# A change to a kernel

A Trainium2 kernel in Tile. Each change is traced through the code before it is run; then its result is given, and at the end why.

## The inputs

From the reference program:

~~~python
D_MODEL = 1024
BATCH = 1
SEQ = 512
DEPTH = 1
GLA_HEADS = 4
GLA_DK = 128
GLA_DV = 128
GLA_RANK = 16
GLA_TAU = 16.0
GLA_CHUNK = 64
CONV_CH = D_MODEL // 2
CONV_K = 3
SWA_Q_HEADS = 8
SWA_KV_HEADS = 2
SWA_HEAD_DIM = 64
SWA_WINDOW = 128
D_FF = 2816
FFN_CONV_K = 3
N_BRANCH = 3
EPS = 1e-6
MIX_SIZES = (
    GLA_HEADS * GLA_DK,
    GLA_HEADS * GLA_DK,
    GLA_HEADS * GLA_DV,
    GLA_HEADS * GLA_DV,
    GLA_RANK,
    CONV_CH,
    CONV_CH,
    CONV_CH,
    SWA_Q_HEADS * SWA_HEAD_DIM,
    SWA_KV_HEADS * SWA_HEAD_DIM,
    SWA_KV_HEADS * SWA_HEAD_DIM,
    N_BRANCH * D_MODEL,
)
D_IN_TOTAL = sum(MIX_SIZES)
N_META = 16
D_MIX = 2 * D_MODEL
HG_WIDTH = D_MIX // 2
HG_DK = 128
HG_HEADS = HG_WIDTH // 128
HG_DV = HG_WIDTH // HG_HEADS
HG_KEY = HG_HEADS * HG_DK
HG_CHUNK = 16
M2_WIDTH = D_MIX - HG_WIDTH
M2_HEADDIM = 64
M2_HEADS = M2_WIDTH // M2_HEADDIM
M2_STATE = 128
M2_GROUPS = 2
M2_HPG = M2_HEADS // M2_GROUPS
M2_GN = M2_GROUPS * M2_STATE
M2_CONV = 4
def setup_inputs(seed=0):
    out = dict(first_inputs(seed))
    for name, value in second_inputs(seed + 1).items():
        if name != "x":
            out[name + "_2"] = value
    return out
def setup_inputs(seed=0):
    import zlib
    import numpy as np
    out = dict(_drawn_inputs(seed))
    spreads = {}
    factors = {'gla_b_alpha': 8.0,
     'gla_norm_g': 7.108,
     'swa_sinks': 8.0,
     'g_ffn': 3.373,
     'hg_lb_logits_2': 8.0,
     'hg_norm_w_2': 3.248,
     'm2_conv_b_2': 3.42,
     'm2_d_2': 2.761,
     'ffn_conv_b_2': 4.798}
    for name, (base, spread) in spreads.items():
        noise = np.random.default_rng([zlib.crc32(name.encode()), seed]).standard_normal(out[name].shape)
        drawn = base * np.exp(spread * noise) if base else spread * noise
        out[name] = jnp.asarray(drawn.astype(out[name].dtype))
    for name, factor in factors.items():
        out[name] = (out[name] * factor).astype(out[name].dtype)
    return out
~~~

## The kernel

This version passes the check below. Parts that the changes do not touch are left out, as marked.

~~~python
from collections import deque
from contextlib import ExitStack
import numpy as np
import concourse.bass as bass
import concourse.tile as tile
from concourse import mybir
from concourse._compat import with_exitstack
F32 = mybir.dt.float32
F32R = mybir.dt.float32r
I32 = mybir.dt.int32
U32 = mybir.dt.uint32
AF = mybir.ActivationFunctionType
ALU = mybir.AluOpType
AX = mybir.AxisListType
PSUM = bass.MemoryType.PSUM
P = 128
D = 1024
T = 512
META = 16
L = T + META
PADL = T + 32
KD = D // P
# ... lines 23 to 27 left out
PAR_SPEC = [
# ... lines 29 to 38 left out
NPAR = _o
# ... lines 40 to 44 left out
class WStream:
    def __init__(self, nc, ap, raw, hl, ahead=2):
        self.nc, self.ap, self.raw, self.hl, self.ahead = nc, ap, raw, hl, ahead
# ... lines 48 to 61 left out
    def prep_to(self, c):
        while self.nprep <= min(c, NCH - 1):
# ... lines 64 to 66 left out
            h = self.hl.tile([P, 1024], F32R, tag="wh", name="wh")
            l = self.hl.tile([P, 1024], F32R, tag="wl", name="wl")
            for o, n in self.parts(i):
                e = slice(o, o + n)
                self.nc.scalar.copy(h[:, e], t[:, e])
# ... lines 72 to 85 left out
class Lane:
    def __init__(self):
        self.q = deque()
        self.cd = 0
    def add(self, gen, delay=0):
        if not self.q:
            self.cd = delay
        self.q.append(gen)
    def step(self):
        while self.q:
            try:
                self.cd += next(self.q[0]) or 1
                return
            except StopIteration:
                self.q.popleft()
    def tick(self, n=1):
        if self.q:
            self.cd -= n
            while self.q and self.cd <= 0:
                self.step()
class Builder:
    def __init__(self, ctx, tc, ins, out):
        self.tc, self.nc, self.ins, self.out = tc, tc.nc, ins, out
        nc = self.nc
        self.const = ctx.enter_context(tc.tile_pool(reuse_waits="tile", name="const", bufs=1))
        self.wraw = ctx.enter_context(tc.tile_pool(reuse_waits="tile", name="wraw", bufs=2))
        self.whl = ctx.enter_context(tc.tile_pool(reuse_waits="tile", name="whl", bufs=3))
        self.stat = ctx.enter_context(tc.tile_pool(reuse_waits="tile", name="stat", bufs=1))
# ... lines 114 to 120 stand in the diff
        return self.acc_p.tile([P, 512], F32, tag="acc", name="acc")
    def sm(self):
        return self.sm_p.tile([P, 512], F32, tag="sm", name="sm")
    def tt(self, out, a, b, op):
        self.nc.vector.tensor_tensor(out=out, in0=a, in1=b, op=op)
    def mul(self, out, a, b):
        self.tt(out, a, b, ALU.mult)
    def add(self, out, a, b):
        self.tt(out, a, b, ALU.add)
    def sub(self, out, a, b):
        self.tt(out, a, b, ALU.subtract)
    def stt(self, out, a, s, b, op0, op1):
        self.nc.vector.scalar_tensor_tensor(out=out, in0=a, scalar=s, in1=b, op0=op0, op1=op1)
    def ts(self, out, a, s1, op0, s2=None, op1=None):
        if op1 is None:
            self.nc.vector.tensor_scalar(out=out, in0=a, scalar1=s1, scalar2=None, op0=op0)
        else:
            self.nc.vector.tensor_scalar(out=out, in0=a, scalar1=s1, scalar2=s2, op0=op0, op1=op1)
    def act(self, out, a, func, scale=1.0, bias=None, accum=None):
        kw = {}
        if bias is not None:
            kw["bias"] = bias
        if accum is not None:
            kw["accum_out"] = accum
        self.nc.scalar.activation(out=out, in_=a, func=func, scale=scale, **kw)
    def mm(self, out, lhsT, rhs, start=True, stop=True):
        self.nc.tensor.matmul(out, lhsT, rhs, start=start, stop=stop)
    def tr(self, out, in_, n=P):
        self.nc.tensor.transpose(out, in_, self.ident[0:n, 0:n])
    def par(self, name, i, n=1):
        o, w = PAR_OFF[name]
        return self.par_t[:, o + i:o + i + n]
    def split(self, h, l, src, scale=None):
        self.act(h, src, AF.Copy, scale=1.0 if scale is None else scale)
        if scale is None:
            self.sub(l, src, h.bitcast(F32))
        else:
            self.stt(l, src, scale, h.bitcast(F32), ALU.mult, ALU.subtract)
    def tick(self, n=1):
        for lane in self.lanes:
            lane.tick(n)
    def flush(self, *lanes):
        ls = [self.lanes[i] for i in lanes]
        while any(l.q for l in ls):
            for l in ls:
                l.step()
    def until(self, test, *lanes):
        while not test():
            for i in lanes:
                self.lanes[i].step()
# ... lines 171 to 174 left out
    def norm(self, gen, delay=2):
# ... lines 176 to 180 left out
        self.lanes[2].add(run(), delay)
    def pass3(self, accs, segs, w, xh, xl, first, last):
        wh, wl = w
        for i, (a, x) in enumerate(((wh, xh), (wh, xl), (wl, xh))):
            for acc, (c0, n) in zip(accs, segs):
                self.mm(acc[:, 0:n], a, x[:, c0:c0 + n], start=first and i == 0, stop=last and i == 2)
    def room(self, n):
        if self.hold and sum(len(a) for _, a in self.pend) + n > 4:
            self.until(lambda: not self.hold, 2)
    def gemm(self, keys, X, segs, evac):
        self.room(len(segs))
        accs = [self.acc() for _ in segs]
        n = len(keys)
        for k, key in enumerate(keys):
# ... lines 195 to 198 left out
        self.pend.append((evac, accs))
        if not self.hold:
            self.run_evacs()
    def gemm16(self, w, gain, segs, groups, evac):
        self.nc.gpsimd.tensor_tensor(out=w, in0=w, in1=gain.unsqueeze(2).to_broadcast([P, KD, 32]), op=ALU.mult)
        accs = [self.sm() for _ in segs]
        for k in range(KD):
            q = slice(32 * (k % groups), 32 * (k % groups) + 32)
            for a, (c0, n) in zip(accs, segs):
                self.mm(a[q, 0:n], w[:, k, :], self.H[:, k, c0:c0 + n], start=k < groups, stop=k + groups >= KD)
            if k % groups == groups - 1:
                self.tick()
        self.pend.append((evac, accs))
        if not self.hold:
            self.run_evacs()
    def rsqrt(self, x, y, t):
        self.ts(y.bitcast(I32), x.bitcast(I32), -0.5, ALU.mult, 1597463007.0, ALU.add)
        for _ in range(3):
            self.stt(t, y, -0.5, y, ALU.mult, ALU.mult)
            self.mul(t, t, x)
            self.stt(y, t, 1.5, y, ALU.add, ALU.mult)
    def small(self, n, nm):
        return self.stat.tile([P, 5], F32, tag="s" + nm[-1], name="s" + nm, bufs=4 if nm[-1] == "y" else 2)[:, 0:n]
    def tok_sums(self, srcs):
        ps = self.sm()
        for j, s in enumerate(srcs):
            n = s.shape[-1]
            self.mm(ps[0:n, j:j + 1], s, self.ones[:, 0:1])
        return ps
    def rstd_of(self, ps, n, dim, nm, part=P):
        x, y, t = self.small(n, nm + "x"), self.small(n, nm + "y"), self.small(n, nm + "t")
        self.ts(x[0:part], ps[0:part, 0:n], 1.0 / dim, ALU.mult, EPS, ALU.add)
        self.rsqrt(x[0:part], y[0:part], t[0:part])
        return y
    def spread(self, cols, dst, pos=0):
        ps = self.sm()
        o = 0
        for c in cols:
            n = c.shape[0]
            self.mm(ps[:, o:o + n], c.to_broadcast([n, P]), self.ident[0:n, 0:n])
            o += n
        self.nc.scalar.copy(dst[:, pos:pos + o], ps[:, 0:o])
    def blocks(self, t, c0=0):
        return [t[:, c0 + b * P:c0 + (b + 1) * P] for b in range(4)]
    def setup(self):
        nc, c = self.nc, self.const
        self.H = c.tile([P, KD, L], F32, name="H")
# ... lines 246 to 254 stand in the diff
        self.W.load_to(0)
        for k in range(1, KD):
            nc.sync.dma_start(out=self.H[:, k, META:L], in_=self.ins["xT"][:, k])
            if k == 2:
                self.W.load_to(1)
        nc.gpsimd.dma_start(out=self.par_t[:, 8:NPAR], in_=self.ins["par"][:, 8:NPAR])
        nc.gpsimd.dma_start(out=cm, in_=self.ins["cm"])
        nc.gpsimd.dma_start(out=self.H[:, :, 0:META], in_=self.ins["metaT"])
# ... lines 263 to 273 left out
    def r_tile(self):
        return self.stat.tile([P, L], F32, tag="R", name="R", bufs=2)
    def swa(self, pool, sq, sk, svt):
        nc = self.nc
        half = [slice(0, 64), slice(64, 128)]
        for b in range(4):
# ... lines 280 to 284 left out
            for j in range(2):
                ps = [self.sm(), self.sm()]
                for i in range(2):
                    for g in range(2):
                        self.mm(ps[g][:, i * 256:i * 256 + nk], sq[2 * j + i][half[g], c], sk[half[g], k0:k0 + nk])
                for i in range(2):
                    for g in range(2):
                        t = 4 * g + 2 * j + i
                        self.stt(p[:, t, 0:nk], self.dist[:, d0:d0 + nk], -(2.0 ** -(t + 1)),
# ... lines 294 to 297 left out
            self.tt(m, m, self.par("sinks", 0, 8), ALU.max)
            self.ts(nm, m, -1.0, ALU.mult)
            self.add(es, nm, self.par("sinks", 0, 8))
            yield 3
            for t in range(8):
                self.act(p[:, t, 0:nk], p[:, t, 0:nk], AF.Exp, bias=nm[:, t:t + 1], accum=dn[:, t:t + 1])
            self.act(es, es, AF.Exp)
# ... lines 305 to 307 left out
            for t in range(8):
                self.ts(p[:, t, 0:nk], p[:, t, 0:nk], dn[:, t:t + 1], ALU.mult)
            yield 7
            pTs = []
            for s in range(nk // P):
                for g in range(2):
                    ps = self.sm()
# ... lines 315 to 320 left out
                    nc.scalar.copy(pT, ps)
                    pTs.append(pT)
                    yield 1
            yield 2
            po = self.sm()
            n = nk // P
            for t in range(4):
                for s in range(n):
                    blk = b if n == 1 else b - 1 + s
                    for g in range(2):
                        self.mm(po[half[g], t * P:(t + 1) * P], svt[:, blk, half[g]],
                                pTs[2 * s + g][:, t * P:(t + 1) * P], start=s == 0, stop=s == n - 1)
            self.split(self.BH["swa"][:, :, c], self.BL["swa"][:, :, c], po.rearrange("p (a b) -> p a b", a=4))
            yield 1
    def gla_head(self, pool, h, q, k, sgr):
# ... lines 336 to 339 left out
        ps = self.sm()
        self.mm(ps, self.wal[:, h * P:(h + 1) * P], self.GAt)
        a1, la, b = t2("a1"), t2("la"), t2("b")
        self.act(a1, ps, AF.Abs)
        self.act(a1, a1, AF.Exp, scale=-1.0)
        self.act(a1, a1, AF.Ln, bias=1.0)
        yield 4
        self.stt(la, ps, 0.0, a1, ALU.min, ALU.subtract)
        nc.vector.tensor_tensor_scan(out=b, data0=self.r64, data1=la, initial=0.0, op0=ALU.mult, op1=ALU.add)
        self.sub(c3(la), c3(b), c3(b)[:, :, 31:32].to_broadcast([P, 8, 64]))
        yield 3
        q1, k2 = t2("q1"), t2("k2")
        self.act(q1, la, AF.Exp, scale=1.0 / 16)
        self.act(k2, la, AF.Exp, scale=-1.0 / 16)
        self.sub(c3(a1), c3(b)[:, :, 63:64].to_broadcast([P, 8, 64]), c3(b))
# ... lines 355 to 358 left out
        self.act(k4, a1, AF.Exp, scale=1.0 / 16)
        self.act(q3, b, AF.Exp, scale=1.0 / 16)
# ... lines 361 to 369 left out
        ps = self.sm()
        for n in range(4):
            self.mm(ps[:, n * P:(n + 1) * P], k2[:, n * P:(n + 1) * P], q1[:, n * P:(n + 1) * P])
        for n in range(4):
            self.mm(ps[0:64, n * P + 64:(n + 1) * P], k4[:, n * P:n * P + 64], q3[:, n * P + 64:(n + 1) * P])
        h2 = lambda t, a: t.rearrange("p (n a c) -> p n a c", a=2, c=64)[:, :, a, :]
        self.mul(h2(k4, 0), h2(k4, 0), e2[:, :, 1:2].to_broadcast([P, 4, 64]))
        self.mul(h2(q3, 1), h2(q3, 1), e2[:, :, 0:1].to_broadcast([P, 4, 64]))
        at = self.attnT[h % 2]
        nc.vector.copy_predicated(at, self.le.bitcast(U32).unsqueeze(1).to_broadcast([P, 4, P]), a4(ps))
        yield 3
        ps = self.sm()
# ... lines 382 to 384 left out
        nc.scalar.copy(k4T, ps)
        yield 2
        S, pk = a4(t2("q1")), self.sm()
        for n in range(3):
            self.mm(pk[:, n * P:(n + 1) * P], k4T[:, n * P:(n + 1) * P], self.GVt[:, n, h * P:(h + 1) * P])
        nc.vector.tensor_copy(S[:, 0, :], pk[:, 0:P])
        for n in (1, 2):
            self.stt(S[:, n, :], S[:, n - 1, :], eb[:, n:n + 1], pk[:, n * P:(n + 1) * P], ALU.mult, ALU.add)
        yield 3
        po = self.sm()
# ... lines 395 to 407 left out
        ps = self.sm()
# ... lines 409 to 416 left out
    def token_rstd(self, accs, dim, R, pos, keep=None):
        ps = self.sm()
# ... lines 419 to 428 left out
    def block1(self):
# ... lines 430 to 451 left out
        R = self.r_tile()
# ... lines 453 to 456 left out
        with ExitStack() as s1:
            br = self.br = s1.enter_context(tc.tile_pool(reuse_waits="tile", name="br", bufs=1))
# ... lines 459 to 466 left out
            with ExitStack() as s2:
                gp = s2.enter_context(tc.tile_pool(reuse_waits="tile", name="gp", bufs=1))
# ... lines 469 to 480 left out
                with tc.tile_pool(reuse_waits="tile", name="sp", bufs=1) as sp:
                    self.dist = sp.tile([P, 256], F32, name="dist")
# ... lines 483 to 536 left out
                with tc.tile_pool(reuse_waits="tile", name="cp", bufs=1) as cp:
# ... lines 538 to 556 left out
            mp = s1.enter_context(tc.tile_pool(reuse_waits="tile", name="mp", bufs=1))
            MH = mp.tile([P, KD, T], F32R, name="MH")
            ML = mp.tile([P, KD, T], F32R, name="ML")
            for m in range(KD):
                gs = []
                for j in range(3):
                    g = mp.tile([P, T], F32, tag=f"g{j}", name=f"g{j}", bufs=2)
# ... lines 564 to 567 left out
                    gs.append(g)
                for j, (nm, wn) in enumerate((("gla", "w_gla_o"), ("conv", "w_conv_o"), ("swa", "w_swa_o"))):
                    def ev_b(a):
# ... lines 571 to 573 left out
                        if j == 2:
                            self.add(gs[2], gs[1], gs[2])
                            self.split(MH[:, m, :], ML[:, m, :], gs[2])
# ... lines 577 to 579 left out
            for m in range(KD):
                def ev_o(a, m=m):
                    h = H[:, m, META:L]
                    self.add(h, h, a[0])
                    self.split(XH[:, m, META:L], XL[:, m, META:L], h, self.par("g_ffn", m))
                    self.sumsq(sqa, m, h)
                self.gemm([("w_o", k, m * P) for k in range(KD)], lambda k: (MH[:, k, :], ML[:, k, :]), [(0, T)], ev_o)
        R = self.r_tile()
        self.norm(self.token_rstd([sqa], D, R, META), 6)
        sqh, sqg = self.sq_acc(), self.sq_acc()
        g1 = self.stat.tile([P, 8], F32, tag="g1", name="g1", bufs=1)
        nc.gpsimd.tensor_tensor(out=g1, in0=self.par("g_final", 0, 8), in1=self.par("norm1", 0, 8), op=ALU.mult)
        def after(m, h, _):
            self.split(XH[:, m, META:L], XL[:, m, META:L], h, g1[:, m:m + 1])
            self.sumsq(sqh, m, h)
            self.ts(h, h, self.par("g_final", m), ALU.mult)
            self.sumsq(sqg, m, h)
        self.ffn("w_up", "fcw", None, "w_down", R, after, True)
        return sqh, sqg
    def ffn(self, up, cw, cb, down, R, after, zero):
# ... lines 600 to 603 left out
        with tc.tile_pool(reuse_waits="tile", name="fp", bufs=1) as fp:
            FH = fp.tile([P, NFF, T], F32R, name="FH")
            FL = fp.tile([P, NFF, T], F32R, name="FL")
            for j in range(NFF):
                cs = []
                for i in range(2):
# ... lines 610 to 614 left out
                    def ev(a, i=i, f=f, u=u, c=c, cs=cs, j=j):
                        o = 2 if zero else 0
                        for ps, (c0, n) in zip(a, segs):
                            self.mul(u[:, o:o + n], ps[:, 0:n], R[:, c0:c0 + n])
                            o += n
                        w = lambda q: self.par(cw, 44 * q + f)
                        if cb is None:
                            self.act(c, u[:, 0:T], AF.Copy, scale=w(0))
                        else:
                            self.act(c, u[:, 0:T], AF.Identity, scale=w(0), bias=self.par(cb, f))
                        self.stt(c, u[:, 1:T + 1], w(1), c, ALU.mult, ALU.add)
                        self.stt(c, u[:, 2:T + 2], w(2), c, ALU.mult, ALU.add)
                        if i == 0:
                            self.act(c, c, AF.Silu)
                        else:
                            self.mul(c, cs[0], c)
                            self.split(FH[:, j, :], FL[:, j, :], c)
                    self.gemm([(up, k, f * P) for k in range(KD)],
                              lambda k: (Xb[0][:, k, :], Xb[1][:, k, :]), segs, ev)
                    cs.append(c)
            for m in range(KD):
                def ev_d(a):
                    parts = ((0, 256), (256, 256)) if m == KD - 1 and not zero else ((0, T),)
# ... lines 638 to 642 left out
    def ev_r(self, dst, accs, segs, R, scale=None, shift=0):
        for a, (c0, n) in zip(accs, segs):
            if scale is None:
                self.mul(dst[:, c0 + shift:c0 + shift + n], a[:, 0:n], R[:, c0:c0 + n])
            else:
                self.stt(dst[:, c0 + shift:c0 + shift + n], a[:, 0:n], scale, R[:, c0:c0 + n], ALU.mult, ALU.mult)
    def silu_half(self, x, t):
        self.act(t, x, AF.Tanh)
        self.stt(x, t, 1.0, x, ALU.add, ALU.mult)
    def meta_norm(self):
        nc, H, st = self.nc, self.H, self.stat
        for k in range(KD):
            self.split(self.XH[:, k, 0:META], self.XL[:, k, 0:META], H[:, k, 0:META], self.par("norm1", k))
            yield 1
        sq = st.tile([P, L], F32, tag="sqt", name="msq", bufs=1)[:, 0:KD * META].rearrange("p (k t) -> p k t", t=META)
# ... lines 658 to 662 left out
        ps = self.tok_sums([s])
# ... lines 664 to 666 left out
        self.spread([y[0:META, 0:1]], self.rmeta)
        yield 1
    def m2_tables(self, mp, dtp):
        nc = self.nc
        N5 = 5 * 16
        w = lambda nm: mp.tile([P, 5, 16], F32, name=nm)
        bc = lambda v: v.unsqueeze(1).to_broadcast([P, 5, 16])
        v, e, s, s2, p = w("dv"), w("de"), w("ds"), w("ds2"), w("dp")
        nc.gpsimd.memset(v, 0.0)
        ps = self.sm()
        for c in range(4):
            self.mm(ps[:, (c + 1) * 16:(c + 2) * 16], dtp[:, META + c * P:META + (c + 1) * P], self.four)
        self.mm(ps[0:16, 0:16], dtp[:, 0:META], self.four)
        p3 = ps[:, 0:N5].rearrange("p (c h) -> p c h", h=16)
        nc.vector.tensor_copy(v[:, 1:5, :], p3[:, 1:5, :])
        nc.vector.tensor_copy(v[0:16, 0, :], p3[0:16, 0, :])
        self.add(v, v, bc(self.par("dtb", 0, 16)))
        self.act(e, v, AF.Abs)
        self.act(e, e, AF.Exp, scale=-1.0)
        self.ts(s, e, 2.0, ALU.add)
# ... lines 687 to 690 left out
        self.ts(p, s2, 1.0 / 19, ALU.mult, 1.0 / 17, ALU.add)
        for k in (15, 13, 11, 9, 7, 5, 3, 1):
            self.mul(p, p, s2)
            self.ts(p, p, 1.0 / k, ALU.add)
        self.mul(p, p, s)
        self.ts(v, v, 0.0, ALU.max)
        self.dt = w("dt")
        self.stt(self.dt, p, 2.0, v, ALU.mult, ALU.add)
        a = mp.tile([P, 16], F32, name="aneg")
        self.act(a, self.par("alog", 0, 16), AF.Exp)
# ... lines 701 to 710 stand in the diff
        self.mm(ps[:, 0:16], self.le[0:16, :], self.da[0:16, 0, :])
        self.mm(ps[:, 144:208], self.ones, self.da[:, 1:5, :])
        self.mm(ps[:, 128:144], self.ones[0:16, :], self.da[0:16, 0, :])
        cum, tot = ps[:, 0:80], ps[:, 128:208]
        f2 = lambda t: t.rearrange("p c h -> p (c h)")
# ... lines 716 to 725 stand in the diff
        u = mp.tile([P, L + 3], F32, tag="mu", name="mu", bufs=2)
        c = mp.tile([P, L + 3], F32, tag="mc", name="mc", bufs=2)[:, 0:L]
        nc.gpsimd.memset(u[:, 0:3], 0.0)
        self.ev_r(u, accs, segs, R, shift=3)
        cw = lambda q: self.m2cw[:, 12 * q + j:12 * q + j + 1]
        self.act(c, u[:, 0:L], AF.Identity, scale=cw(0), bias=cw(4))
        for q in (1, 2, 3):
            self.stt(c, u[:, q:q + L], cw(q), c, ALU.mult, ALU.add)
        self.silu_half(c, u[:, 0:L])
        return c
    def to_tokens(self, c, dst):
        yield 1
        ps = self.sm()
        for b in range(4):
            self.tr(ps[:, b * P:(b + 1) * P], c[:, META + b * P:META + (b + 1) * P])
        self.nc.scalar.copy(dst[:, 1:5, :], ps.rearrange("p (a b) -> p a b", a=4))
        ps = self.sm()
        self.tr(ps[0:META, 0:P], c[:, 0:META])
        self.nc.scalar.copy(dst[0:META, 0, :], ps[0:META, 0:P])
        yield 1
    def m2_core(self, mp, g, C, btm, cbm, xtm):
        nc = self.nc
        S = mp.tile([P, 512], F32, name=f"S{g}")
        hs = slice(8 * g, 8 * g + 8)
        h3 = lambda t: t.rearrange("p (h d) -> p h d", d=64)
        dims = [(META, slice(0, META))] + [(P, slice(META + i * P, META + (i + 1) * P)) for i in range(4)]
        def prepare(c):
# ... lines 753 to 791 stand in the diff
            if c < 4:
                pu = self.sm()
                self.mm(pu, btm[0:n, c, :], xde[0:n])
# ... lines 795 to 802 stand in the diff
            if c == 0:
                nc.scalar.copy(S, pu)
            elif c < 4:
                self.mul(h3(S), h3(S), self.cd[:, c, hs].unsqueeze(2).to_broadcast([P, 8, 64]))
                self.add(S, S, pu)
            if c < 4:
                nxt = prepare(c + 1)
# ... lines 810 to 816 stand in the diff
            else:
                self.add(t[0:n], t[0:n], pd[0:n])
                nc.gpsimd.tensor_tensor(out=x, in0=x, in1=t[0:n], op=ALU.add)
        yield 3
        self.core_done[g] = True
    def hg_head(self, hp, h, f, hv, st, prev, back):
        nc = self.nc
# ... lines 824 to 836 left out
        self.sub(c3(bm), c3(B), c3(B)[:, :, 15:16].to_broadcast([P, 17, 32]))
        yield 2
        Qm, Km = self.h0.tile([P, PADL], F32, tag="ha", name="Qm", bufs=1), bm
        st["a"] = True
        self.act(Qm, bm, AF.Exp)
        self.act(Km, bm, AF.Exp, scale=-1.0)
        F = hp.tile([P, 72], F32, tag="hF", name="hF", bufs=2)
# ... lines 844 to 846 left out
        tot = F[:, 50:55]
# ... lines 848 to 850 left out
        self.sub(el, Bl, Bm)
# ... lines 852 to 856 left out
        nc.vector.tensor_copy(tot[:, 0:1], cs[:, 0:1])
        nc.vector.tensor_copy(tot[:, 1:5], b4(cs[:, 1:17])[:, :, 3])
        self.sub(fq, cs, Bl)
        self.add(fq, fq, Bm)
        self.sub(fk[:, 0:1], tot[:, 0:1], fq[:, 0:1])
        self.sub(b4(fk[:, 1:17]), tot[:, 1:5].unsqueeze(2).to_broadcast([P, 4, 4]), b4(fq[:, 1:17]))
        self.act(F[:, 0:55], F[:, 0:55], AF.Exp)
        self.act(G, G, AF.Exp)
# ... lines 865 to 872 left out
        bc = lambda t, m, w: t.unsqueeze(2).to_broadcast([P, m, w])
# ... lines 874 to 881 left out
        self.mul(v4(Q64), hw(Qm, 1), lq2.unsqueeze(3).to_broadcast([P, 4, 2, 32]))
        self.mul(v4(K64), hw(Km, 0), lk2.unsqueeze(3).to_broadcast([P, 4, 2, 32]))
# ... lines 884 to 886 left out
        ps = self.sm()
        p3 = ps.rearrange("p (a b) -> p a b", a=4)
        at, at0 = self.hat, self.hat0
        for i in range(4):
            self.mm(p3[:, i, :], sc(Km, i), sc(Qm, i))
        for i in range(4):
            for g in range(2):
                self.mm(p3[64 * g:64 * g + 32, i, 64 * g + 32:64 * g + 64], K32[:, 2 * i + g, :], Q32[:, 2 * i + g, :])
        for i in range(4):
            for g in range(2):
                self.mm(p3[32 * g:32 * g + 32, i, 64:128], K64[:, 2 * i + g, :],
                        Q64[:, 2 * i:2 * i + 2, :].rearrange("p a b -> p (a b)"))
        ps0 = self.sm()
        self.mm(ps0[0:32, 0:32], Km[:, 0:32], Qm[:, 0:32])
# ... lines 901 to 903 left out
        nc.vector.copy_predicated(at, self.le.bitcast(U32).unsqueeze(1).to_broadcast([P, 4, P]), p3)
        nc.vector.copy_predicated(at0[0:32, 0:32], self.le[0:32, 0:32].bitcast(U32), ps0[0:32, 0:32])
# ... lines 906 to 908 left out
        def to_tok(src, dst):
            ps = self.sm()
            for i in range(4):
                self.tr(ps[:, i * P:(i + 1) * P], sc(src, i))
            nc.scalar.copy(dst[:, 1:5, :], ps.rearrange("p (a b) -> p a b", a=4))
            ps = self.sm()
            self.tr(ps[0:32, 0:P], src[:, 0:32])
            nc.scalar.copy(dst[0:32, 0, :], ps[0:32, 0:P])
# ... lines 917 to 922 left out
        back.add(self.hg_back(hp, h, at, at0, Q1, kt, vt, tot, st), 3)
        yield 1
    def hg_back(self, hp, h, at, at0, Q1, kt, vt, tot, st):
        nc = self.nc
        sc = lambda t, i: t[:, 32 + i * P:32 + (i + 1) * P]
        bc = lambda t, m, w: t.unsqueeze(2).to_broadcast([P, m, w])
        pk = self.sm()
        S = hp.tile([P, 4, P], F32, tag="hS", name="hS", bufs=1)
        for i in range(4):
            self.mm(pk[:, i * P:(i + 1) * P], kt[:, i, :], vt[:, i, :])
        for i in range(4):
            if i == 0:
                nc.vector.tensor_copy(S[:, 0, :], pk[:, 0:P])
            else:
                self.stt(S[:, i, :], S[:, i - 1, :], tot[:, i:i + 1], pk[:, i * P:(i + 1) * P], ALU.mult, ALU.add)
        yield 4
        po, po0 = self.sm(), self.sm()
        for i in range(5):
            o = po0[:, 0:P] if i == 0 else po[:, (i - 1) * P:i * P]
            self.mm(o, at0 if i == 0 else at[:, i - 1, :], vt[:, i, :], start=True, stop=i == 0)
            if i:
                self.mm(o, sc(Q1, i - 1), S[:, i - 1, :], start=False, stop=True)
# ... lines 945 to 954 left out
        self.ts(on0, po0[:, 0:P], r[:, 0:1], ALU.mult)
        yield 11
        ps, ps0 = self.sm(), self.sm()
        for i in range(4):
            self.tr(ps[:, i * P:(i + 1) * P], on[:, i * P:(i + 1) * P])
        self.tr(ps0[:, 0:P], on0)
        oT = self.hoT[h]
        self.act(oT[:, 2:], ps, AF.Copy, scale=self.par("hg_w", h))
        self.act(oT[:, 0:2], ps0[:, 30:32], AF.Copy, scale=self.par("hg_w", h))
        st["o"] = True
        yield 1
    def block2(self, sqh, sqg):
# ... lines 967 to 973 stand in the diff
            x, y, t = (st.tile([P, 8], F32, name="q" + i) for i in "xyt")
            r1, r3 = y[:, 0:4], y[:, 4:8]
            self.ts(x[:, 0:4], s1[:, 0:4], 1.0 / D, ALU.mult, EPS, ALU.add)
            self.ts(t[:, 0:4], x[:, 0:4], EPS, ALU.mult)
            self.stt(x[:, 4:8], s2[:, 0:4], 1.0 / D, t[:, 0:4], ALU.mult, ALU.add)
            self.rsqrt(x, y, t)
# ... lines 980 to 987 stand in the diff
        self.norm(norm2(), 10)
        segs = [(0, 264), (264, 264)]
        segq = [(META - 2, 256), (META + 254, 258)]
        X = self.X()
        WI = lambda c: [("w_in_2", k, c) for k in range(KD)]
        with ExitStack() as sy:
            yp = sy.enter_context(tc.tile_pool(reuse_waits="tile", name="yp", bufs=1))
            self.m2cw = yp.tile([P, 60], F32, name="m2cws")
            self.ts(self.m2cw, self.par("m2cw", 0, 60), 0.5, ALU.mult)
# ... lines 997 to 1003 left out
            s0x = sy.enter_context(ExitStack())
            h0 = self.h0 = s0x.enter_context(tc.tile_pool(reuse_waits="tile", name="h0", bufs=1))
# ... lines 1006 to 1008 left out
            l0, l1 = self.par("lb", 0, 8), self.par("lb", 8, 8)
            self.tt(lm, l0, l1, ALU.max)
            self.sub(le2[:, 0:8], l0, lm)
            self.sub(le2[:, 8:16], l1, lm)
            self.act(le2, le2, AF.Exp)
            self.add(lm, le2[:, 0:8], le2[:, 8:16])
            nc.vector.reciprocal(lm, lm)
            self.mul(lb, le2[:, 0:8], lm)
            self.ts(lm, lb, -0.5, ALU.mult, 0.5, ALU.add)
            self.add(lb, lb, lm)
            with tc.tile_pool(reuse_waits="tile", name="m2", bufs=1) as mp:
# ... lines 1020 to 1025 stand in the diff
                wdt = mp.tile([P, 512], F32, tag="xde", name="wdt")[:, 0:32 * KD].rearrange("p (k c) -> p k c", k=KD)
                nc.sync.dma_start(out=wdt, in_=self.ins["wdt"])
                def bc_gen(g, tb):
                    Bt, C, cbm = tb[0], Cs[g], cbms[g]
                    yield from self.to_tokens(Bt, btms[g])
                    yield 8
                    nc.scalar.copy(C, tb[1])
                    yield 2
                    ps = self.sm()
                    for i in range(4):
                        s = slice(META + i * P, META + (i + 1) * P)
                        self.mm(ps[:, i * P:(i + 1) * P], Bt[:, s], C[:, s])
                    self.mul(cbm[:, 1:5, :], ps.rearrange("p (a b) -> p a b", a=4),
                             self.le.unsqueeze(1).to_broadcast([P, 4, P]))
                    ps = self.sm()
                    self.mm(ps[0:META, 0:META], Bt[:, 0:META], C[:, 0:META])
                    self.mul(cbm[0:META, 0, 0:META], ps[0:META, 0:META], self.le[0:META, 0:META])
                    yield 1
                def proj_bc(g):
                    tb = []
                    self.gemm(WI(MB + g * P), X, segs, lambda a: tb.append(self.m2_conv(mp, a, segs, R, 8 + g)))
                    self.gemm(WI(MC + g * P), X, segs, lambda a: tb.append(self.m2_conv(mp, a, segs, R, 10 + g)))
                    self.until(lambda: not self.hold, 2)
                    self.lanes[0].add(bc_gen(g, tb), 3)
                def proj_x(j):
                    t = []
                    self.gemm(WI(MX + j * P), X, segs, lambda a: t.append(self.m2_conv(mp, a, segs, R, j)))
                    self.lanes[1].add(self.to_tokens(t[0], xtm[:, :, j * P:(j + 1) * P]), 10)
                    if j % 4 == 3:
# ... lines 1055 to 1057 left out
                            yield 1
                        self.lanes[1].add(mark())
                        def core():
                            while not self.x_done[g]:
                                yield 1
                            yield from self.m2_core(mp, g, Cs[g], btms[g], cbms[g], xtm)
                        self.lanes[0].add(core())
                self.x_done = [False, False]
# ... lines 1066 to 1072 stand in the diff
                proj_bc(1)
                for j in range(4, 8):
                    proj_x(j)
                yzs = []
                sqas = {}
                def z_gen(j):
                    z, g = yzs[j], j // 4
                    while not self.core_done[g]:
# ... lines 1081 to 1083 left out
                    ps, ps0 = self.sm(), self.sm()
                    for i in range(4):
                        self.tr(ps[:, i * P:(i + 1) * P], xtm[:, i + 1, j * P:(j + 1) * P])
                    self.tr(ps0[:, 0:P], xtm[:, 0, j * P:(j + 1) * P])
                    self.mul(z[:, 2:], z[:, 2:], ps)
                    self.mul(z[:, 0:2], z[:, 0:2], ps0[:, META - 2:META])
                    self.sumsq_w(sqas[g], j % 4, z, W2)
                    yield 2
                    if j % 4 == 3:
                        yield 4
                        Rg = self.r_tile()
                        yield from self.rms_spread(sqas[g], 512, Rg, 0)
                        yield 2
                        for jj in range(4 * g, 4 * g + 4):
                            zz = yzs[jj]
                            self.mul(zz, zz, Rg[:, 0:W2])
                            self.split(YH[8 + jj], YL[8 + jj], zz, self.par("m2w", jj))
                            yield 2
                for j in range(8):
                    def ev_z(a, j=j):
                        tag, bufs = (("mu", 2), ("mu", 2), ("mc", 2), ("mc", 2), ("z", 1))[j % 5]
                        z = mp.tile([P, L + 3], F32, tag=tag, name="z", bufs=bufs)[:, 0:W2]
                        yzs.append(z)
                        self.ev_r(z, a, segq, R, 0.5, shift=2 - META)
# ... lines 1108 to 1110 left out
                    self.lanes[1].add(z_gen(j), 4)
                hq = {}
                def ev_f(h):
                    def ev(a):
                        if h:
                            self.until(lambda: sts[h - 1]["a"], 0, 2)
                        hq["f"] = f = h0.tile([P, PADL], F32, tag="ha", name="hf", bufs=1)
                        self.ev_r(f, a, segs, R, 0.5, shift=16)
                        self.act(f[:, 16:], f[:, 16:], AF.Tanh)
                        self.ts(f[:, 16:], f[:, 16:], self.lm[:, h:h + 1], ALU.mult, self.lb[:, h:h + 1], ALU.add)
                    return ev
                def ev_q(h, s):
                    def ev(a):
                        if h:
                            self.until(lambda: sts[h - 1]["qd"], 0, 2)
                        hq["q"] = q = h0.tile([P, PADL], F32, tag="hq", name="hq", bufs=1)
                        nc.gpsimd.memset(q[:, 0:30], 0.0)
                        th = st.tile([P, L], F32, tag="sqt", name="hth", bufs=1)[:, 0:W2]
                        self.ev_r(q, a, segq, R, 0.5, shift=16)
# ... lines 1130 to 1134 left out
                sts.append(s0)
                self.gemm(WI(HF), X, segs, ev_f(0))
                self.gemm(WI(HQ), X, segq, ev_q(0, s0))
                def ev_v(h, s):
                    def ev(a):
# ... lines 1140 to 1143 left out
                        self.ev_r(v, a, segs, R, shift=16)
# ... lines 1145 to 1148 left out
                self.flush(0, 1)
            yq = sy.enter_context(tc.tile_pool(reuse_waits="tile", name="yq", bufs=1))
            for i in range(8):
                y_tiles(yq, i)
            with tc.tile_pool(reuse_waits="tile", name="hp", bufs=1) as hp:
# ... lines 1154 to 1164 left out
                def gate(h):
                    def ev_g(a):
# ... lines 1167 to 1170 left out
                        self.ev_r(g, a, segq, R, 0.5, shift=2 - META)
                        self.silu_half(g, th)
                        def fin():
# ... lines 1174 to 1177 left out
                            self.split(YH[h], YL[h], g)
                            sts[h]["g"] = True
                            yield 1
                        self.lanes[1].add(fin())
                    self.gemm(WI(HG + h * P), X, segq, ev_g)
                for h in range(8):
                    if h:
                        s = dict.fromkeys(("q", "v", "o", "a", "qd", "vd", "rd", "g"), False)
                        sts.append(s)
                        self.gemm(WI(HF + h * P), X, segs, ev_f(h))
                        self.gemm(WI(HQ + h * P), X, segq, ev_q(h, s))
                    s = sts[h]
# ... lines 1190 to 1195 stand in the diff
                        self.hold = False
                        self.run_evacs()
                        gate(0)
# ... lines 1199 to 1204 stand in the diff
                        h = H[:, m, META - 2:L]
                        for ps, (c0, n) in zip(a, [(0, 256), (256, 258)]):
                            self.add(h[:, c0:c0 + n], h[:, c0:c0 + n], ps[:, 0:n])
                        self.split(XH[:, m, META - 2:L], XL[:, m, META - 2:L], h, self.par("norm2", m))
                        self.sumsq_w(sqa, m, h, W2)
                    return ev
                def y_k(i):
# ... lines 1212 to 1215 left out
                for m in range(KD):
                    self.gemm([("w_out_2", k, m * P) for k in ks], y_k,
                              [(0, 256), (256, 258)], ev_o(m))
                self.flush(0, 2, 1)
        R = self.r_tile()
        self.norm(self.rms_spread(sqa, D, R, META - 2), 6)
# ... lines 1222 to 1224 left out
        def turn(m):
            if m % 4 == 0:
                tiles[:] = [self.sm() for _ in range(4)]
            for b in range(4):
                self.tr(tiles[b][:, (m % 4) * P:(m % 4 + 1) * P], H[:, m, META + b * P:META + (b + 1) * P])
            if m == 3:
                for b in range(4):
                    nc.scalar.copy(H[:, b, META:L], tiles[b])
            yield 1
        x0 = self.small(4, "x")
        def sums():
            ps = self.acc()
            for b in range(4):
                self.mm(ps[:, b:b + 1], sqa[:, b * P:(b + 1) * P], self.ones[:, 0:1])
            self.ts(x0, ps[:, 0:4], 1.0 / D, ALU.mult, EPS, ALU.add)
            yield 1
        def after(m, h, o):
            if m < KD - 1:
# ... lines 1243 to 1245 left out
            self.ts(h, h, self.par("fin", m), ALU.mult)
            if m == KD - 2:
                self.lanes[1].add(sums(), 10)
            if m < KD - 1 or o:
                self.lanes[0].add(turn(m), 5)
        self.ffn("ffn_w_up_2", "fcw2", "fcb2", "ffn_w_down_2", R, after, False)
        ps = self.acc()
        for b in range(4):
            self.mm(ps[:, b:b + 1], sq7[:, b * P:(b + 1) * P], self.ones[:, 0:1])
        self.flush(0, 1)
        x, y, t = self.small(4, "fx"), self.small(4, "fy"), self.small(4, "ft")
        self.stt(x, ps[:, 0:4], 1.0 / D, x0, ALU.mult, ALU.add)
        self.rsqrt(x, y, t)
        for b in range(4):
            o = self.out[b * P:(b + 1) * P, :]
            lo, hi = H[:, b, META:L], H[:, 4 + b, META:L]
            self.ts(lo, lo, y[:, b:b + 1], ALU.mult)
            nc.sync.dma_start(out=o[:, 0:T], in_=lo)
            self.act(hi, tiles[b], AF.Copy, scale=y[:, b:b + 1])
# ... lines 1265 to 1272 left out
    def rms_spread(self, acc, dim, R, pos):
        cols = [acc[:, 2 + b * P:2 + (b + 1) * P] for b in range(4)]
        ps = self.tok_sums(cols)
        ps2 = self.tok_sums([acc[:, 0:2]])
        r = self.rstd_of(ps, 4, dim, "n")
        r2 = self.rstd_of(ps2, 1, dim, "m", 2)
        yield 6
        self.spread([r[:, b:b + 1] for b in range(4)], R, pos + 2)
        self.spread([r2[0:2, 0:1]], R, pos)
def np_consts():
# ... lines 1283 to 1290 stand in the diff
    r32 = np.broadcast_to((np.arange(PADL) % 32 != 0), (P, PADL)).astype(np.float32)
    r4 = np.broadcast_to(((np.arange(17) + 3) % 4 != 0) & (np.arange(17) > 0), (P, 17)).astype(np.float32)
    return cm, dist, r64, r32, r4
def fm(v):
    v = np.asarray(v).reshape(-1, P)
    return v.T
def host_inputs(a, rec):
    A = {k: np.asarray(v) for k, v in a.items()}
    cm, dist, r64, r32, r4 = np_consts()
    rep = lambda v: np.broadcast_to(np.asarray(v).reshape(1, -1), (P, np.size(v)))
    par = {
# ... lines 1302 to 1309 left out
    for n, w in PAR_SPEC:
        assert par[n].shape == (P, w), (n, par[n].shape)
    par = np.concatenate([par[n] for n, _ in PAR_SPEC], 1).astype(np.float32, copy=False)
    wts = np.zeros((NCH, P, 1024), np.float32)
    i64 = np.arange(64)
    for i, (name, k, c) in enumerate(rec):
        w = A[name][0]
        if name == "w_swa_o":
            rows = np.concatenate([k * 64 + i64, (4 + k) * 64 + i64])
            t = w[rows, c:c + P]
        elif isinstance(c, tuple) and c[0] == "sq":
            cols = np.concatenate([SQ + c[1] * 64 + i64, SQ + (4 + c[1]) * 64 + i64])
# ... lines 1322 to 1326 left out
    xT = np.ascontiguousarray(A["x"][0].T.reshape(KD, P, T).transpose(1, 0, 2))
    mT = np.ascontiguousarray(A["meta_tokens_2"].T.reshape(KD, P, META).transpose(1, 0, 2))
    w16 = {}
    for n, (name, c) in {"wga": ("w_in", GA), "wdt": ("w_in_2", MDT)}.items():
        w16[n] = np.zeros((P, KD, 32), np.float32)
        w16[n][:, :, :16] = A[name][0][:, c:c + 16].reshape(KD, P, 16).transpose(1, 0, 2)
    wal = np.zeros((P, T), np.float32)
    for q in range(3):
        wal[32 * q:32 * q + 16] = A["gla_w_alpha"][0]
    wal[96] = A["gla_b_alpha"]
# ... lines 1337 to 1343 stand in the diff
def kernel_body(ctx: ExitStack, tc: tile.TileContext, ins, out):
    b = Builder(ctx, tc, ins, out)
    b.setup()
    b.block2(*b.block1())
    return b.W.rec
def kernel(**inputs):
    import concourse.bacc as _bacc
# ... lines 1351 to 1360 left out
~~~

## The check

Each version is built for the chip and then run in the instruction-level simulator with its race detector on. The run must end, and the outputs must be finite and agree with the reference within bounds. A version can fail by a data race, a semaphore race, a deadlock, NaN or inf, wrong values, a read of memory that it has not written, or a refusal by the build. The simulator fills memory that was never written with NaN and refuses most reads of bytes that still belong to an earlier tile. Tile gives a tile its slot at its first write; tiles of one tag take their slots in the order in which the code first writes them, while other ready work may be reordered; a deadlock over slots is found when the kernel is built.

## Change 1, to the kernel above

~~~diff
--- before.py
+++ after.py
@@ -114,7 +114,7 @@
         self.acc_p = ctx.enter_context(tc.tile_pool(reuse_waits="tile", name="accp", bufs=4, space=PSUM))
         self.sm_p = ctx.enter_context(tc.tile_pool(reuse_waits="tile", name="smp", bufs=4, space=PSUM))
         self.W = WStream(nc, ins["wts"], self.wraw, self.whl)
-        self.lanes = [Lane() for _ in range(3)]
+        self.lanes = [Lane() for _ in range(4)]
         self.hold = False
         self.pend = []
     def acc(self):
@@ -246,9 +246,9 @@
         self.XH = c.tile([P, KD, L], F32R, name="XH")
         self.XL = c.tile([P, KD, L], F32R, name="XL")
         self.par_t = c.tile([P, NPAR], F32, name="par_t")
-        cm = c.tile([P, 4 * P + 16], F32, name="cm")
-        self.four = cm[:, 4 * P:]
-        self.ident, self.le, self.gt, self.ones = (cm[:, i * P:(i + 1) * P] for i in range(4))
+        cm = c.tile([P, 3 * P + 16], F32, name="cm")
+        self.four = cm[:, 3 * P:]
+        self.ident, self.le, self.ones = (cm[:, i * P:(i + 1) * P] for i in range(3))
         nc.scalar.preload_act_table_set("exp_and_others")
         nc.sync.dma_start(out=self.H[:, 0, META:L], in_=self.ins["xT"][:, 0])
         nc.scalar.dma_start(out=self.par_t[:, 0:8], in_=self.ins["par"][:, 0:8])
@@ -701,10 +701,6 @@
         self.ts(a, a, -1.0, ALU.mult)
         self.da = w("da")
         self.mul(self.da, self.dt, bc(a))
-        self.dah, self.dal = (mp.tile([P, 5, 16], F32R, name=f"da{i}") for i in "hl")
-        self.gtr = mp.tile([P, P], F32R, name="gtr")
-        nc.scalar.copy(self.gtr, self.gt)
-        self.split(self.dah, self.dal, self.da)
         yield 12
         ps = self.sm()
         self.mm(ps[:, 16:80], self.le, self.da[:, 1:5, :])
@@ -716,10 +712,19 @@
         self.ei, self.cd, self.dte = w("ei"), w("cd"), w("dte")
         self.act(f2(self.ei), cum, AF.Exp)
         self.act(f2(self.cd), tot, AF.Exp)
-        nc.vector.tensor_copy(f2(v), cum)
-        self.sub(f2(self.dte), tot, f2(v))
+        self.ncum = w("ncum")
+        self.ts(f2(self.ncum), cum, -1.0, ALU.mult)
+        self.add(f2(self.dte), tot, f2(self.ncum))
         self.act(self.dte, self.dte, AF.Exp)
         self.mul(self.dte, self.dte, self.dt)
+        ct = mp.tile([P, 8, P], F32, tag="seg", name="ct", bufs=2)
+        ps, ps0 = self.sm(), self.sm()
+        for c in range(4):
+            self.mm(ps[0:16, c * P:(c + 1) * P], self.da[:, c + 1, :], self.le)
+        self.mm(ps0[0:16, 0:P], self.da[0:16, 0, :], self.le[0:16, :])
+        nc.scalar.copy(ct[0:16, 1:5, :], ps[0:16].rearrange("p (a b) -> p a b", a=4))
+        nc.scalar.copy(ct[0:16, 0, :], ps0[0:16, 0:P])
+        nc.gpsimd.dma_start(out=self.cumd.rearrange("c h t -> h c t"), in_=ct[0:16, 0:5, :])
         yield 2
     def m2_conv(self, mp, accs, segs, R, j):
         nc = self.nc
@@ -753,39 +758,24 @@
             n = dims[c][0]
             x = xtm[0:n, c, 512 * g:512 * g + 512]
             b64 = lambda t: t[0:n, c, hs].unsqueeze(2).to_broadcast([n, 8, 64])
-            srs, xde = [], None
-            for hh in range(2):
-                h0 = 8 * g + 4 * hh
-                sr = []
-                for i, da in enumerate((self.dah, self.dal)):
-                    t = mp.tile([P, 4, P], F32R, tag=f"sr{i}", name="sr", bufs=2)
-                    da = da[0:n, c, h0:h0 + 4].bitcast(F32).unsqueeze(2).to_broadcast([n, 4, n])
-                    nc.gpsimd.tensor_tensor(out=t[0:n, :, 0:n], in1=da, op=ALU.mult,
-                                            in0=self.le[0:n, 0:n].unsqueeze(1).to_broadcast([n, 4, n]))
-                    sr.append(t)
-                srs.append(sr)
+            seg, xde = mp.tile([P, 8, P], F32, tag="seg", name="seg", bufs=2), None
+            nc.gpsimd.dma_start(out=seg, in_=self.cumd[c, hs, :].unsqueeze(0).to_broadcast([P, 8, P]))
             xdt = mp.tile([P, 512], F32, tag="xdt", name="xdt", bufs=2)
             self.mul(h3(xdt[0:n]), h3(x), b64(self.dt))
             if c < 4:
                 xde = mp.tile([P, 512], F32, tag="xde", name="xde", bufs=1)
                 self.mul(h3(xde[0:n]), h3(x), b64(self.dte))
-            return srs, xdt, xde
+            return seg, xdt, xde
         nxt = prepare(0)
         yield 4
         for c in range(5):
             n, tok = dims[c]
-            srs, xdt, xde = nxt
+            seg, xdt, xde = nxt
             x = xtm[0:n, c, 512 * g:512 * g + 512]
             b64 = lambda t: t[0:n, c, hs].unsqueeze(2).to_broadcast([n, 8, 64])
-            Ls = []
-            for hh in range(2):
-                ps = self.sm()
-                p3 = ps[:, 0:4 * n].rearrange("p (h i) -> p h i", i=n)
-                for i, t in enumerate(srs[hh]):
-                    self.mm(p3[0:n], self.gtr[0:n, 0:n], t[0:n, :, 0:n], start=i == 0, stop=i == 1)
-                Lm = mp.tile([P, 4, P], F32, tag="Lm", name="Lm", bufs=2)
-                self.act(Lm[0:n, :, 0:n], p3[0:n], AF.Exp)
-                Ls.append(Lm)
+            Lm = seg[0:n, :, 0:n]
+            for h in range(8):
+                self.act(Lm[:, h, :], Lm[:, h, :], AF.Exp, bias=self.ncum[0:n, c, 8 * g + h:8 * g + h + 1])
             if c:
                 po = self.sm()
                 self.mm(po[0:n], C[:, tok], S)
@@ -795,8 +785,7 @@
             md = self.par("m2d", 8 * g, 8)[0:n].unsqueeze(2).to_broadcast([n, 8, 64])
             nc.gpsimd.tensor_tensor(out=h3(x), in0=h3(x), in1=md, op=ALU.mult)
             yield 2
-            for hh in range(2):
-                self.mul(Ls[hh][0:n, :, 0:n], Ls[hh][0:n, :, 0:n], cbm[0:n, c, 0:n].unsqueeze(1).to_broadcast([n, 4, n]))
+            self.stt(Lm, Lm, 1.0, cbm[0:n, c, 0:n].unsqueeze(1).to_broadcast([n, 8, n]), ALU.min, ALU.mult)
             if c:
                 t = mp.tile([P, 512], F32, tag="yt", name="yt", bufs=1)
                 self.mul(h3(t[0:n]), h3(po[0:n]), b64(self.ei))
@@ -810,7 +799,7 @@
             yield 5
             pd = self.sm()
             for h in range(8):
-                self.mm(pd[0:n, 64 * h:64 * h + 64], Ls[h // 4][0:n, h % 4, 0:n], xdt[0:n, 64 * h:64 * h + 64])
+                self.mm(pd[0:n, 64 * h:64 * h + 64], Lm[:, h, :], xdt[0:n, 64 * h:64 * h + 64])
             yield 1
             if c == 0:
                 self.add(x, pd[0:n], x)
@@ -967,7 +956,7 @@
         nc, tc, st = self.nc, self.tc, self.stat
         H, XH, XL = self.H, self.XH, self.XL
         W2 = T + 2
-        R, R1 = self.r_tile(), self.r_tile()
+        R = self.r_tile()
         def norm2():
             s1 = self.tok_sums(self.blocks(sqh))
             s2 = self.tok_sums(self.blocks(sqg))
@@ -980,8 +969,11 @@
             yield 6
             self.spread([r3[:, b:b + 1] for b in range(4)], R, META)
             nc.vector.tensor_copy(R[:, 0:META], self.rmeta)
-            self.spread([r1[:, b:b + 1] for b in range(4)], R1, META)
+            self.r1 = r1
         def resid():
+            R1 = self.r_tile()
+            self.spread([self.r1[:, b:b + 1] for b in range(4)], R1, META)
+            yield 8
             for k in range(KD):
                 self.mul(H[:, k, META:L], H[:, k, META:L], R1[:, META:L])
                 yield 6
@@ -1020,6 +1012,8 @@
                 xtm = mp.tile([P, 5, D], F32, name="xtm")
                 nc.gpsimd.memset(xtm[:, 0, :], 0.0)
                 Cs = [mp.tile([P, L], F32, name=f"mC{g}") for g in range(2)]
+                dp = sy.enter_context(tc.tile_pool(reuse_waits="tile", name="dp", bufs=1, space=bass.MemoryType.DRAM))
+                self.cumd = dp.tile([5, 16, P], F32, name="cumd")
                 btms = [mp.tile([P, 5, P], F32, name=f"btm{g}") for g in range(2)]
                 cbms = [mp.tile([P, 5, P], F32, name=f"cbm{g}") for g in range(2)]
                 self.core_done = [False, False]
@@ -1066,7 +1060,6 @@
                 proj_bc(0)
                 dtp = mp.tile([P, L + 3], F32, tag="mu", name="dtp", bufs=2)[:, 0:L]
                 self.gemm16(wdt, self.par("norm1", 0, KD), segs, 4, lambda a: self.ev_r(dtp, a, segs, R))
-                self.lanes[2].add(resid())
                 self.lanes[0].add(self.m2_tables(mp, dtp))
                 for j in range(4):
                     proj_x(j)
@@ -1190,6 +1183,8 @@
                     self.hoT[h] = hp.tile([P, W2], F32, tag="hoT", name="hoT", bufs=2)
                     self.lanes[0].add(self.hg_head(hp, h, hq["f"], hq, s, sts[h - 1] if h else None, self.lanes[2]),
                                       2 if h else 0)
+                    if h == 1:
+                        self.lanes[3].add(resid(), 4)
                     if h:
                         self.gemm(WI(HI + h * P), X, segs, ev_v(h, s))
                     else:
@@ -1199,6 +1194,7 @@
                     if h > 1:
                         gate(h - 1)
                 gate(7)
+                self.flush(3)
                 sqa = st.tile([P, L], F32, tag="sqa", name="sqa", bufs=2)
                 def ev_o(m):
                     def ev(a):
@@ -1283,8 +1279,7 @@
     i = np.arange(P)
     ident = np.eye(P)
     le = (i[:, None] <= i[None, :])
-    gt = (i[:, None] > i[None, :])
-    cm = np.concatenate([ident, le, gt, np.ones((P, P)), i[:, None] % 32 == i[:16]], 1).astype(np.float32)
+    cm = np.concatenate([ident, le, np.ones((P, P)), i[:, None] % 32 == i[:16]], 1).astype(np.float32)
     dist = P + i[:, None] - np.arange(256)[None, :]
     dist = np.where((dist >= 0) & (dist < P), dist, 1e30).astype(np.float32)
     r64 = np.broadcast_to((np.arange(T) % 64 != 0), (P, T)).astype(np.float32)
@@ -1337,7 +1332,7 @@
     return {"xT": xT, "metaT": mT, "par": np.ascontiguousarray(par), "cm": cm, "dist": dist, "r64": r64,
             "r32": r32, "r4": r4, "wal": wal, "wts": wts, **w16}
 IN_SHAPES = {
-    "xT": (P, KD, T), "metaT": (P, KD, META), "par": (P, NPAR), "cm": (P, 4 * P + 16), "dist": (P, 256),
+    "xT": (P, KD, T), "metaT": (P, KD, META), "par": (P, NPAR), "cm": (P, 3 * P + 16), "dist": (P, 256),
     "r64": (P, T), "r32": (P, PADL), "r4": (P, 17), "wal": (P, T), "wts": (NCH, P, 1024), "wga": (P, KD, 32), "wdt": (P, KD, 32),
 }
 @with_exitstack
~~~

### Trace

1. The hunks, in order.
 - `self.lanes` grows from 3 to 4.
 - `cm` loses the `gt` block: width 4P+16 becomes 3P+16, `four` moves to column 3P, and `ones` moves to block 2.
 - `m2_tables` drops `dah`, `dal` and `gtr`. It adds `ncum`, a `ct` tile (tag `seg`, bufs 2), two `sm` banks and a DMA into DRAM tile `cumd`.
 - `m2_core` drops tags `sr0`, `sr1` and `Lm`. It adds `seg` [P,8,P] filled by DMA, eight Exp activations with bias, a fused min/mult, and new `pd` operands.
 - `block2` moves `R1` into `resid` and keeps `self.r1`.
 - DRAM pool `dp` and `cumd` [5,16,P] are new.
 - `resid` moves from lane 2 to lane 3, added at h == 1, with `self.flush(3)` after `gate(7)`.
 - `np_consts` and `IN_SHAPES` follow `cm`.

2. Constants. The host concatenates ident, le, ones and a 16-wide block: 128·3+16 = 400 columns. The tile and `IN_SHAPES` are both 3·128+16 = 400. `range(3)` gives ident 0:128, le 128:256 and ones 256:384, with `four` at 384:400. No printed line of the new version reads `gt`. The left-out lines cannot be examined for it.

3. Who writes `ct`? For c = 0..3, `ps[0:16, c*P:(c+1)*P]` is da[:, c+1, :] transposed times `le`: K=128, M=16, N=128. Element [h,i] is the sum of da[j,h] over j ≤ i, which is the cumulative sum at token i. The four writes cover columns 0:512 of one bank. `ps0[0:16, 0:P]` uses da[0:16,0,:] and le[0:16,:], with K=16, giving all 128 columns; columns past 15 repeat the total. Every matmul starts its own group and none accumulates later, so clearing a bank's bits harms nothing. ScalarE copies fill `ct[0:16, 1:5]` and `ct[0:16, 0]`. The DMA reads `ct[0:16, 0:5, :]`, exactly the written set.

4. Who writes `cumd`? The destination view h c t is [16,5,128], matching the source, and each of the 5·16·128 elements is named once. The reader takes `cumd[c, hs, :]` for c 0..4 and hs 0:8 or 8:16, all written. DMAs on one queue are not ordered by the queue, as the Trainium skill states in DMA: Bandwidth & Descriptors, so a completion wait is needed between the store and the load. `cumd` is a pool tile, and read-after-write on tiles is tracked from access history with semaphores generated. The order in code also holds: `m2_tables` is queued on lane 0 before any `core()`, and a lane runs its generators one after another.

5. `ncum`. `cum` is ps[:, 0:80]. Columns 0:16 come from le[0:16,:] with K=16, M=128, so all 128 rows are written; columns 16:80 come from the other matmul. `ncum` is −cum, and `dte` = tot + ncum has one PSUM input and one SBUF input, which VectorE allows. This equals the old tot − cum.

6. Is the decay right? On partition j, the loaded row holds cum_i along the free axis and the bias is −cum_j, giving exp(cum_i − cum_j). The old path, gt contracted with le·da, gave the sum of da over k with j < k ≤ i, the same quantity for i ≥ j. The bias index `8*g + h` reaches 15 at g=1, h=7, inside 16. At c=0, n=16, and the slice is seg[0:16,:,0:16]; at c=4, n=128 and the slice is the whole tile. The DMA fills all of seg in both cases.

7. What of i < j? da is negative, so cum_i − cum_j is positive and may be large; with 128 tokens the exponent could exceed 88 and Exp would give +inf. The old path gave exp(0) there. The next reader is `self.stt(Lm, Lm, 1.0, cbm..., ALU.min, ALU.mult)`: min(inf, 1) = 1, then times cbm, which was multiplied by `le` and is 0 there. Thus 1·0 = 0 and no NaN forms. No other reader sees the value before the min, since `pd` follows it. Valid entries are at most 1, so the min changes only rounding above 1. Whether the exponent overflows rests on `alog` and `dtb`, whose draws are not printed. An inf would be temporary; the output remains finite.

8. Precision. Subtracting two fp32 sums of perhaps a few hundred leaves an absolute error near 1e-5 or 1e-4, a relative error of that size in the decay. This is small, though larger than before.

9. Slots of tag `seg`. First writes go ct, seg(0), seg(1), and so on. In trip c, `prepare(c + 1)` makes the next seg while Lm of trip c is still awaited by `pd`: two live, two slots. For g=0, seg(0) takes the free slot, and seg(1) takes ct's after its DMA. At trip 1, seg(2) needs seg(0), whose last reader is `pd` of trip 0, earlier in code. The last trip prepares nothing. For g=1, the core follows on the same lane, so the same count holds and no cycle forms.

10. Matmul operands. `Lm[:, h, :]` is [n,n] F32 and xdt [n,64] F32, output pd[0:n, 64 columns]. For c=0, K=M=16. `seg` and `ncum` are both F32. Growth: seg takes 2·4096 = 8192 bytes, against 8192 for sr plus 4096 for Lm plus the split tiles removed. Space falls.

11. Tag `R`, bufs 2. Before, R and R1 were both alive early. Now R lives through the gates, and Rg(0) and Rg(1) follow each other in the other slot. Their readers are in lane 1, flushed by `self.flush(0, 1)` before the `hp` loop. R1 is written later, at h ≥ 1, and read until `flush(3)`. The final R comes after that. At most two are alive at each step.

12. `resid` on H. It reads `self.r1`, part of the uniquely named `qy` tile, set long before in `norm2`. It scales H[:, k, META:L] for eight k. `ev_o` adds the output projection into H, and `self.flush(3)` drains lane 3 before the first `w_out_2` gemm. No printed line reads H between the old and new place. The value is unchanged, only later.

13. Extra `sm` bank in lane 3. `spread` takes one bank and copies it out in the same step. hg_back may hold `po` and `po0` across a yield; hg_head's `ps`, `ps0` are read by the copy_predicated lines, with 901-903 left out. A fifth holder would need a yield between those, and no printed line shows one. In `m2_tables`, the two new banks are likewise consumed in one step.

14. Pool nesting. `dp` enters `sy` inside the `m2` block and outlives it, but it is a DRAM pool and `mp` is SBUF, so their address ranges do not stack on each other. `cumd` stays alive past its last read.

15. Weighing. The riskiest new accesses are the broadcast load of `cumd`, closed by dependency tracking on the pool tile, and the unmasked Exp, closed by the min before the masked product. A remaining doubt is an intermediate inf. The forecast is that the build succeeds and the values agree.

Verdict before the run: it passes the check (chance of passing: 77 in 100).

### Result

The version produced NaN or inf.

~~~text
NonfiniteError: dt.float32@seg_7016_set+256:[[1024, 128], [1, 128]]_acted has 1837 nonfinite elements, 11.212158203125%
~~~

## Trying a fix

Step 7 found the overflow but excused the inf as temporary. The check refuses it at `Exp`: `seg_7016`, row 1024, offset 256, is `Lm[:, 2, :]`; 1837 of 16384 outputs (11.2 percent) are nonfinite above the masked diagonal, before `ALU.min` acts. The exponent must be capped first.

~~~diff
--- before.py
+++ after.py
@@ -775,6 +775,7 @@
             b64 = lambda t: t[0:n, c, hs].unsqueeze(2).to_broadcast([n, 8, 64])
             Lm = seg[0:n, :, 0:n]
-            for h in range(8):
-                self.act(Lm[:, h, :], Lm[:, h, :], AF.Exp, bias=self.ncum[0:n, c, 8 * g + h:8 * g + h + 1])
+            self.add(Lm, Lm, self.ncum[0:n, c, hs].unsqueeze(2).to_broadcast([n, 8, n]))
+            self.ts(Lm, Lm, 0.0, ALU.min)
+            self.act(Lm, Lm, AF.Exp)
             if c:
                 po = self.sm()
~~~

VectorE forms cum_i − cum_j and caps it at 0, so `Exp` stays within 0 to 1; causal entries are already at most 0 up to rounding, and masked ones meet zeros in `cbm`. No tile is added. The new broadcast add and in-place 3-D operands have printed precedents. Remaining risks are rounding from subtracting the sums and a later fault in the moved `resid` or the DRAM round trip, which the early stop could have hidden. Chance of passing: 86 in 100.

The patched version passed the check.

The run confirms that capping the exponent before `AF.Exp` clears the nonfinite result, and no later fault showed; the patched version was not run on a chip. The entries with i < j, where the overflow arises, lie below the diagonal of the [j, i] tile, not above it as the try says. The patch cures the fault: in each trip of the chunk loop it adds two VectorE instructions and turns eight activations into one, giving up the addition fused into `bias`. The `1.0, ALU.min` left in `self.stt` has become needless, since `Exp` now receives at most 0. No other printed `Exp` takes a difference from `cumd`.

## Why change 1 failed

The rule is that the check lists "NaN or inf" as a failure without limiting it to outputs, and it tests the result of an activation on the way. Before the change, `gtr` contracted with le·da gave an empty sum for i < j, so `Exp` received 0 there and a sum of negative terms elsewhere.

On a chip, by the code's arithmetic, the inf would leave no trace if the min gives 1, since `cbm` is zero there.

The trace in hindsight. Step 7 reached the exact spot, then closed on "An inf would be temporary; the output remains finite". That assumed that only outputs are tested. It also treated the later `ALU.min` as protection, though each activation stores its own result first.

The values of `alog` and `dtb` are not printed, so overflow was likely rather than certain. Still, a sum of up to 127 terms of one sign, and the removal of a `gt` contraction that held every exponent at or below 0, should have ranked it first. Step 15 kept it as "a remaining doubt" yet forecast agreement, and wrongly called the unmasked Exp "closed by the min before the masked product".

The recounts in steps 2, 3 and 10 hold. Step 8's error figures rest on a supposed size of the sums, and sums of a few hundred could also overflow `Exp` in step 7. The patched version keeps the subtraction of two cumulative sums from step 8, and passed with it.

To carry over. When a masked or summed exponent is replaced by a difference of cumulative sums, check the sign and size of the argument on the discarded side at the Exp itself. A clamp or zero mask in a later instruction does not keep the stored intermediate finite.
